# A change to a kernel

A Trainium2 kernel in raw Bass. Each change is traced through the code before it is run; then its result is given, and at the end why.

## The inputs

From the reference program:

~~~python
D_MODEL = 1024
BATCH = 1
SEQ = 512
DEPTH = 2
GRID_W = 64
CTX_LEN = 256
EPS = 1e-6
POOL_WINDOWS = (2, 4, 8, 16)
POOL_GROUPS = len(POOL_WINDOWS)
POOL_GROUP_DIM = D_MODEL // 8
POOL_WIDTH = POOL_GROUPS * POOL_GROUP_DIM
SGU_HEADS = 4
SGU_HEAD_DIM = D_MODEL // 8
SGU_WIDTH = SGU_HEADS * SGU_HEAD_DIM
CHUNK = 128
AB_IN = 2 * POOL_WIDTH + 3 * SGU_WIDTH
AB_MIX = POOL_WIDTH + SGU_WIDTH
FNET_HEADS = 4
FNET_HEAD_DIM = D_MODEL // 8
FNET_WIDTH = FNET_HEADS * FNET_HEAD_DIM
MLA_HEADS = 8
QK_NOPE = 64
QK_ROPE = 32
V_DIM = 64
Q_LORA = D_MODEL // 4
KV_LORA = D_MODEL // 8
MLA_WIDTH = MLA_HEADS * V_DIM
CD_IN = 2 * FNET_WIDTH + Q_LORA + KV_LORA + QK_ROPE + MLA_WIDTH
CD_MIX = FNET_WIDTH + MLA_WIDTH
ROPE_AXIS = QK_ROPE // 2
ROPE_BASE = 10000.0
Q_BLOCK = 128
ALPHA = (2 * DEPTH) ** 0.25
BETA = (8 * DEPTH) ** -0.25
N_EVEN = (DEPTH + 1) // 2
N_ODD = DEPTH // 2
DEPTH_2 = 1
MEM_LEN = 256
NEG_INF = -1e30
CONV_WIDTH = 512
CONV_KERNEL = 31
NSA_HEADS = 8
def setup_inputs(seed=0):
    out = dict(first_inputs(seed))
    for name, value in second_inputs(seed + 1).items():
        if name != "x":
            out[name + "_2"] = value
    return out
def setup_inputs(seed=0):
    import zlib
    import numpy as np
    out = dict(_drawn_inputs(seed))
    spreads = {}
    factors = {'ctx': 8.0,
     'c_ctx': 8.0,
     'ab_b_mod': 8.0,
     'ab_pool_scale': 8.0,
     'ab_sgu_b': 8.0,
     'ab_ln_b': 5.016,
     'cd_b_mod': 8.0,
     'cd_q_norm': 8.0,
     'cd_kv_norm': 8.0,
     'cd_w_q_up': 8.0,
     'cd_w_kv_up': 4.739,
     'cd_ln_b': 4.885,
     'mix_norm_g_2': 6.101,
     'conv_dw_b_2': 3.562,
     'conv_ln_g_2': 6.211,
     'conv_ln_b_2': 7.481,
     'cmp_pos_2': 8.0,
     'cmp_b1_2': 8.0,
     'cmp_b2_2': 8.0,
     'mem_q_norm_g_2': 8.0,
     'mem_kv_norm_g_2': 8.0,
     'peer_norm_g_2': 8.0,
     'peer_w_q_2': 4.14,
     'peer_sub_keys_2': 4.157,
     'peer_u_2': 4.603,
     'peer_v_2': 4.144,
     'final_norm_g_2': 2.823}
    for name, (base, spread) in spreads.items():
        noise = np.random.default_rng([zlib.crc32(name.encode()), seed]).standard_normal(out[name].shape)
        drawn = base * np.exp(spread * noise) if base else spread * noise
        out[name] = __import__('jax').numpy.asarray(drawn.astype(out[name].dtype))
    for name, factor in factors.items():
        out[name] = (out[name] * factor).astype(out[name].dtype)
    return out
~~~

## The kernel

This version passes the check below. Parts that the changes do not touch are left out, as marked.

~~~python
import numpy as np
import concourse.bass as bass
from concourse import mybir
from contextlib import ExitStack
D, L, LC, P = 1024, 512, 256, 128
T = L + LC
KC = D // P
EPS = 1e-6
ALPHA = 4 ** 0.25
NEG = -1e30
SEGS = [(0, L), (L, LC)]
POOL_WINDOWS = (2, 4, 8, 16)
HEADS, QK, DV = 8, 96, 64
N_CMP = 31
TAPS = 31
# ... lines 16 to 32 left out
    def turn(self, n, avoid=()):
        out = []
        for _ in range(n):
            while self.next in avoid:
                self.next = (self.next + 1) % 8
            out.append(self.take(self.next))
            self.next = (self.next + 1) % 8
        return out
    def align(self):
        self.next = 0
def build(nc, a, out):
# ... lines 44 to 50 left out
    with ctx:
        def sem(name):
            return ctx.enter_context(nc.semaphore(name))
        KB = 256
        arena = ctx.enter_context(nc.sbuf_tensor("arena", [P, 195 * KB + 64], fp32))
# ... lines 56 to 61 left out
        def area(kb, *shape, dt=None):
            n = int(np.prod(shape))
            v = arena[:, int(kb * KB):int(kb * KB) + n]
            if dt is not None:
                v = v.bitcast(dt)
            if len(shape) == 2:
                v = v.rearrange("p (a b) -> p a b", b=shape[1])
            elif len(shape) == 3:
                v = v.rearrange("p (a b c) -> p a b c", b=shape[1], c=shape[2])
            elif len(shape) == 4:
                v = v.rearrange("p (a b c d) -> p a b c d", b=shape[1], c=shape[2], d=shape[3])
            return v
# ... lines 74 to 99 left out
        MODR_AB = area(144, 3 * D)
        MODR_CD = area(96, 3 * D)
        KT = area(96, HEADS, T)
        QT = area(120, HEADS, L)
# ... lines 104 to 112 left out
        CQ = area(164, 2, L)
# ... lines 114 to 116 left out
        WQUP = area(177, 2, 768)
        WKVUP = area(183, D)
        ROPE = area(187, 2, L)
        RTMP = area(191, L)
        NEWTON = ctx.enter_context(nc.sbuf_tensor("newton", [P, 1024], fp32))
# ... lines 122 to 127 left out
        RROT = area(195, 32)
        QN = area(96, 4, L)
        QR = area(104, 4, L)
        KC2 = area(112, 2, 2, L)
        KS = area(120, L)
        KW = area(122, L)
        VSW = area(124, 4, 256)
        CMPW1 = area(128, 2, 16, P)
        UC = area(144, 4, L + TAPS - 1)
# ... lines 137 to 145 left out
        RMAT = area(182, P)
# ... lines 147 to 150 left out
        VCT = area(184, P)
        RS2 = area(185, L)
        PC = area(187, 4, 32)
        PTC = area(188, L)
        P2 = area(72, 2, L)
        PT2 = area(76, 2, L)
        SB2 = area(169, 4, L)
        SQ2 = area(72, 4, L)
        TMP2 = area(88, 2, L)
        ANG = area(190, L)
        ANK = area(192, L)
        POSI = area(188, L, dt=i32)
        MEMT = area(128, KC, LC)
        MEMSQ = area(136, KC, LC)
        MK = area(112, KC, LC)
        MV = area(120, 2, D)
        MQ = area(128, KC, L)
        MO = area(144, KC, L)
        MP = area(160, 2, LC)
        MPT = area(162, 2, LC)
        RSM = area(192, LC)
        HTT = area(96, 4, D)
        HNT = area(112, 4, D)
# ... lines 174 to 176 left out
        HNC = area(176, D)
# ... lines 178 to 180 left out
        UROW = [area(kb, D) for kb in (48, 52, 56, 60, 64, 68, 180, 184)]
        VPLACES = [16 * (b % RING) for b in range(N_BLOCKS - 3, N_BLOCKS)] + [128]
        VROW = [area(kb + 4 * i, D) for kb in VPLACES for i in range(4)]
# ... lines 184 to 192 left out
        cond = sm(16).rearrange("p (k s) -> p k s", s=2)
# ... lines 194 to 232 left out
        names = """w_used small_loaded inputs_loaded const_ready dve_step cond_ready mod_ab_ready mod_cd_ready
            h1_dve h1_act x_scaled sgu_stats sgu_var sgu_sqrt vn_ready ug_ready ab_const_loaded residual
            centered squared rstd_ready scaled norm_ready h_ready fft_const_loaded mla_const_loaded
            lora_sq lora_ready k_rope_ready p_max p_ready pt_used nsa_const_loaded pos_loaded angles cos_sin rooted
# ... lines 237 to 240 left out
        S = {n: sem(n) for n in names}
# ... lines 242 to 244 left out
        def bank(j, n=512, lo=0, p0=0, p1=P):
            return psum[p0:p1, j[0] * 512 + lo:j[0] * 512 + lo + n]
        def claim(pe, j):
            if j[1] > 1:
                pe.wait_ge(bank_free[j[0]], j[1] - 1)
        def done(ins, j):
            ins.then_inc(bank_full[j[0]], 1)
        def full(eng, j):
            eng.wait_ge(bank_full[j[0]], j[1])
        def freed(ins, j):
            ins.then_inc(bank_free[j[0]], 1)
        def read_out(eng, jobs):
            last = {}
            for b, n in jobs:
                last[b] = max(n, last.get(b, 0))
            for b, n in last.items():
                eng.wait_ge(bank_free[b], n)
        J = Jobs()
        j_mod_ab_rows = J.turn(6)
        j_mod_ab = J.turn(1)
        j_ab_tok = J.turn(12)
        j_ab_feat = J.turn(24)
        j_pool = J.turn(8)
        j_poolw = J.turn(8)
# ... lines 269 to 276 stand in the diff
        j_kr = J.turn(2)
        j_fin = J.turn(4)
        j_fg = J.turn(4)
        j_dg = J.turn(4)
        j_lora = J.turn(3)
        j_dft1 = J.turn(8)
# ... lines 283 to 292 stand in the diff
        j_o1 = [None] * 4
        for i in range(N1):
            j_s1[i] = J.take(2 * (i % 2))
            j_pt1[i] = J.take(4)
# ... lines 297 to 302 left out
        j_ln_cd = [mean_cd, J.turn(1)]
        j_pos += J.turn(1)
        j_rms_mix = J.turn(1)
        j_ca = J.turn(4)
# ... lines 307 to 315 stand in the diff
        HEAD2 = [(jj, g) for jj in range(4) for g in range(2)]
        ITEMS2 = [(hh, qt, br) for hh in range(8) for qt in range(4) for br in range(2)]
        j_cs = [None] * 8
        j_cpt = [None] * 8
# ... lines 320 to 322 left out
        for hh in range(8):
# ... lines 324 to 327 left out
            if hh == 1:
                j_rms_mem = [J.take(5)]
# ... lines 330 to 392 left out
        def _(pe):
# ... lines 394 to 398 left out
            def feat(j, w, src, lo, n, m=P, ready=None):
                claim(pe, j)
                kc = KC
                for k in range(kc):
                    if ready is not None:
# ... lines 404 to 415 stand in the diff
                read_out(pe, jobs)
                claim(pe, job)
                for c in range(24):
                    ins = nc.tensor.transpose(bank(job, 2, 2 * c), mod_rows[0:2, c * P:(c + 1) * P], ident[0:2, 0:2])
                done(ins, job)
            def release_block(job):
                pe.wait_ge(bank_full[job[0]], job[1])
                pe.sem_inc(S["w_used"], 1)
            def sum_step(job, src, lo, n, k, kc=KC):
                if k == 0:
                    claim(pe, job)
                ins = mm(bank(job, n), ones[:, :], src[:, k, lo:lo + n], start=(k == 0), stop=(k == kc - 1))
                if k == kc - 1:
                    done(ins, job)
            def output(name, jobs, src, segs, step):
                for c in range(8):
                    if c % 4 == 0:
                        w = weights(name, c // 4)
                    for s, (lo, n) in enumerate(segs):
                        feat(jobs[len(segs) * c + s], w[:, c % 4, :, :], src, lo, n)
                    if c % 4 == 3:
                        release_block(jobs[len(segs) * c + len(segs) - 1])
# ... lines 438 to 441 left out
            def norm_sum(job, src, lo, n, kc, ready, r0):
                claim(pe, job)
                for k in range(kc):
                    pe.wait_ge(ready, r0 + k + 1)
                    ins = mm(bank(job, n), ones[:, :], src[:, k, lo:lo + n], start=(k == 0), stop=(k == kc - 1))
                done(ins, job)
# ... lines 448 to 450 left out
            modulation_rows("ab_mod", j_mod_ab_rows)
            modulation_columns(j_mod_ab_rows, j_mod_ab[0], MODR_AB)
            pe.wait_ge(S["h1_dve"], KC)
            pe.wait_ge(S["h1_act"], KC)
            for half in range(2):
                w = weights("ab_in", half)
                for t in range(6):
                    j = j_ab_tok[6 * half + t]
# ... lines 459 to 463 left out
            for b in range(3):
                w = weights("ab_in", 2 + b)
                for c in range(4):
                    for s, (lo, n) in enumerate(SEGS):
# ... lines 468 to 471 left out
            for g in range(4):
                for s, (tiles, first) in enumerate(((4, 0), (2, 4))):
                    j = j_pool[2 * g + s]
                    claim(pe, j)
                    for t in range(tiles):
                        src = [q for q in (t - 1, t, t + 1) if 0 <= q < tiles]
                        for q in src:
                            m = 3 if q == t - 1 else 4 if q == t + 1 else (0 if t == 0 else 2 if t == tiles - 1 else 1)
                            ins = mm(bank(j, P, t * P), A_tok[:, first + q, g * P:(g + 1) * P], POOLM[:, g, m, :],
                                     start=(q == src[0]), stop=(q == src[-1]))
                    done(ins, j)
            for g in range(4):
                for s, (lo, n) in enumerate(SEGS):
# ... lines 485 to 489 left out
            for h in range(4):
                for s, (tiles, first) in enumerate(((4, 0), (2, 4))):
# ... lines 492 to 497 left out
                    done(ins, j)
            read_out(pe, j_poolw + j_sgu)
            def ab_mean(c):
                for s, (lo, n) in enumerate(SEGS):
# ... lines 502 to 510 stand in the diff
                feat(j_cq[c], w[:, c, :, :], H, 0, L, ready=0 if c == 0 else None)
            pe.wait_ge(S["h_ready"], 16)
            for s, (lo, n) in enumerate(SEGS):
                feat(j_ckv[s], w[:, 2, :, :], H, lo, n)
            for s, (lo, n) in enumerate(SEGS):
                feat(j_kr[s], w[:, 3, :, :], H, lo, n, m=32)
            release_block(j_kr[1])
            for b, jobs in ((1, j_fin), (2, j_fg), (3, j_dg)):
                w = weights("cd_in", b)
                for c in range(4):
                    feat(jobs[c], w[:, c, :, :], H, 0, L)
                release_block(jobs[3])
# ... lines 523 to 526 left out
            for s, (lo, n) in enumerate(SEGS):
# ... lines 528 to 550 left out
                for k in range(4):
                    ins = mm(bank(j_fnet[m]), FNETW[:, k, m * P:(m + 1) * P], SPEC[:, k, :], start=(k == 0), stop=(k == 3))
                done(ins, j_fnet[m])
            read_out(pe, j_kr)
            pe.wait_ge(S["mla_const_loaded"], 48)
# ... lines 556 to 561 stand in the diff
                    claim(pe, j)
                    done(mm(bank(j, n), WKVUP[:, hp * P:(hp + 1) * P], CKV[:, lo:lo + n], start=True, stop=True), j)
# ... lines 564 to 584 stand in the diff
                j = j_pt1[i]
                claim(pe, j)
                pe.wait_ge(S["p_ready"], i + 1)
                for kt in range(6):
                    ins = nc.tensor.transpose(bank(j, P, kt * P), PB[:, i % 2, kt * P:(kt + 1) * P], ident[:, :])
                done(ins, j)
            def values1(i):
                h, qt = divmod(i, 4)
# ... lines 593 to 597 left out
                for kt in range(6):
                    ins = mm(bank(jo, P, qt * P, p0=r, p1=r + 64), VT[:, kt, h * 64:(h + 1) * 64],
# ... lines 600 to 630 left out
            norm_sum(j_rms_mix[0], SQ, 0, L, KC, S["squared"], 24)
            for b, jobs in ((0, j_ca), (1, j_cb), (2, j_q2), (3, j_k2)):
                w = weights("in2", b)
                for c in range(4):
                    feat(jobs[c], w[:, c, :, :], H, 0, L, ready=16 if (b, c) == (0, 0) else None)
# ... lines 636 to 654 stand in the diff
                for lp in range(16):
                    src = KC2[:, kv, :, 2 * lp:2 * lp + 16 * (N_CMP - 1) + 1:16]
                    ins = mm(bank(j, 2 * N_CMP), CMPW1[:, kv, lp, :], src, start=(lp == 0), stop=(lp == 15))
                done(ins, j)
            read_out(pe, j_hid)
            claim(pe, j_kct[0])
            for g in range(2):
                ins = mm(bank(j_kct[0], N_CMP, p0=64 * g, p1=64 * g + 64), CMPW2[:, 0, :], HD[:, 0, N_CMP * g:N_CMP * (g + 1)],
# ... lines 663 to 665 left out
            for g in range(2):
                mm(bank(j_vct[0], 64, 64 * g, p1=N_CMP), ones[0:1, 0:N_CMP], rows[0:1, 512:576], start=True, stop=False)
                ins = mm(bank(j_vct[0], 64, 64 * g, p1=N_CMP), HD[:, 1, N_CMP * g:N_CMP * (g + 1)], CMPW2[:, 1, :],
                         start=False, stop=True)
            done(ins, j_vct[0])
            read_out(pe, j_v2 + j_kct + j_vct + j_qr2 + j_kr2)
            def cmp_scores(hh):
# ... lines 673 to 676 left out
                for qt in range(4):
                    ins = mm(bank(j, P, P * qt), QN[r:r + 64, jj, qt * P:(qt + 1) * P], KCT[r:r + 64, :],
                             start=True, stop=True)
                done(ins, j)
            def cmp_transpose(hh):
# ... lines 682 to 684 left out
                for qt in range(4):
                    ins = nc.tensor.transpose(bank(j, P, qt * P, p1=N_CMP), PC[:, qt, 0:N_CMP], ident[:, :])
                done(ins, j)
            def cmp_values(hh):
# ... lines 689 to 693 left out
                mm(bank(jo, L, p0=64 * g, p1=64 * g + 64), VCT[0:N_CMP, 64 * g:64 * g + 64], PTC[0:N_CMP, :],
                   start=True, stop=False).then_inc(S["cmp_pt_used"], 1)
            def scores2(i):
                hh, qt, br = ITEMS2[i]
                jj, g = HEAD2[hh]
                r, n = 64 * g, (qt + 1) * P
                j = j_s2[i]
                claim(pe, j)
                src = KW if br else KS
                q = QR[r:r + 64, jj, qt * P:(qt + 1) * P]
                done(mm(bank(j, n), q, src[r:r + 64, 0:n], start=True, stop=True), j)
            def transpose2(i):
                hh, qt, br = ITEMS2[i]
# ... lines 707 to 709 left out
                for kt in range(qt + 1):
                    ins = nc.tensor.transpose(bank(j, P, kt * P), P2[:, i % 2, kt * P:(kt + 1) * P], ident[:, :])
                done(ins, j)
            def values2(i):
                hh, qt, br = ITEMS2[i]
# ... lines 715 to 717 left out
                for kt in range(qt + 1):
                    ins = mm(bank(jo, P, qt * P, p0=64 * g, p1=64 * g + 64), VSW[:, kt, P * br + 64 * g:P * br + 64 * g + 64],
                             PT2[:, i % 2, kt * P:(kt + 1) * P], start=False, stop=(i % 8 == 7 and kt == qt))
# ... lines 721 to 729 left out
            for i in range(64):
# ... lines 731 to 742 left out
                if i == 10:
                    norm_sum(j_rms_mem[0], MEMSQ, 0, LC, KC, S["mem_sq"], 0)
# ... lines 745 to 747 left out
            for b in range(2):
                w = weights("mem_k", b)
                for c in range(4):
                    feat(j_mk[4 * b + c], w[:, c, :, :], MEMT, 0, LC)
# ... lines 752 to 776 left out
            def scores3(i):
                h, qt = divmod(i, 4)
                j = j_s3[i]
                claim(pe, j)
                for c in range(2):
                    ins = mm(bank(j, LC), MQ[:, 2 * h + c, qt * P:(qt + 1) * P], MK[:, 2 * h + c, :], start=(c == 0), stop=(c == 1))
# ... lines 783 to 790 left out
            def values3(i):
                h, qt = divmod(i, 4)
                if qt == 0:
# ... lines 794 to 796 left out
                for c in range(2):
                    jo = j_o3[h][c]
                    for kt in range(2):
                        ins = mm(bank(jo, P, qt * P), MV[:, kt, h * 256 + c * P:h * 256 + (c + 1) * P],
                                 MPT[:, i % 2, kt * P:(kt + 1) * P], start=(kt == 0), stop=(kt == 1))
                    if qt == 3:
                        done(ins, jo)
                if qt == 3:
# ... lines 805 to 822 left out
            def token_major(jobs, src):
                for t in range(4):
                    for q in range(2):
                        j = jobs[2 * t + q]
                        claim(pe, j)
                        for m in range(4):
                            ins = nc.tensor.transpose(bank(j, P, m * P), src[:, 4 * q + m, t * P:(t + 1) * P], ident[:, :])
# ... lines 830 to 861 left out
            for jobs in j_sc:
                read_out(pe, jobs)
# ... lines 864 to 877 left out
        def _(act):
            fn = nc.scalar.activation
            def copy_out(j, dst, n=512, func=ACT.Copy, p0=0, p1=P, free=True, lo=0):
                full(act, j)
# ... lines 882 to 891 stand in the diff
            for k in range(KC):
                fn(H[:, k, L:T], X[:, k, L:T], ACT.Identity, bias=mod_ab[:, k, 1:2], scale=mod_ab[:, 8 + k, 1:2])\
                    .then_inc(S["h1_act"], 1)
            act.wait_ge(S["h1_dve"], KC)
# ... lines 896 to 898 left out
            for t in range(6):
                copy_out(j_ab_tok[t], A_tok[:, t, :])
            for t in range(6):
                copy_out(j_ab_tok[6 + t], V_tok[:, t, :])
            for c in range(4):
                for s, (lo, n) in enumerate(SEGS):
                    copy_out(j_ab_feat[2 * c + s], GA[:, c, lo:lo + n], n, ACT.Silu)
            for c in range(4):
                for s, (lo, n) in enumerate(SEGS):
                    copy_out(j_ab_feat[16 + 2 * c + s], GB[:, c, lo:lo + n], n, ACT.Silu)
            act.wait_ge(S["sgu_var"], 24)
            fn(sgu_rstd[:, :], mv[:, :, 1], ACT.Sqrt, bias=eps_col[:, :]).then_inc(S["sgu_sqrt"], 1)
            def squares(dst, src, lo, n, kc, ready=None, r0=0):
                for k in range(kc):
                    if ready is not None:
                        act.wait_ge(ready, r0 + k + 1)
                    fn(dst[:, k, lo:lo + n], src[:, k, lo:lo + n], ACT.Square).then_inc(S["squared"], 1)
            def root(j, dst, n):
                read_out(act, [j])
                fn(dst, NEWTON[:, 0:n], ACT.Sqrt).then_inc(S["rooted"], 1)
            def gain_bias(lo, n, g, b, kc, buf, r0):
                for k in range(kc):
                    act.wait_ge(S["scaled"], r0 + k + 1)
                    fn(buf[:, k, lo:lo + n], buf[:, k, lo:lo + n], ACT.Identity, bias=vc(b, k), scale=vc(g, k))\
# ... lines 923 to 932 stand in the diff
                copy_out(j_cq[c], CQ[:, c, :])
            for s, (lo, n) in enumerate(SEGS):
                copy_out(j_ckv[s], CKV[:, lo:lo + n], n)
            for s, (lo, n) in enumerate(SEGS):
                copy_out(j_kr[s], KR[0:32, lo:lo + n], n, p1=32)
            read_out(act, j_cq + j_ckv)
            for c in range(2):
                fn(CQSQ[c][:, :], CQ[:, c, :], ACT.Square).then_inc(S["lora_sq"], 1)
            fn(LSQ[:, :], CKV[:, :], ACT.Square).then_inc(S["lora_sq"], 1)
            for c in range(4):
                copy_out(j_fin[c], F_IN[:, c, :])
            for jobs, dst in ((j_fg, FG), (j_dg, DG)):
                for c in range(4):
                    copy_out(jobs[c], dst[:, c, :], func=ACT.Silu)
            root(j_lora[0], RSQ[:, :], L)
            root(j_lora[1], RSKV[:, 0:L], L)
            root(j_lora[2], RSKV[:, L:T], LC)
            for n in range(8):
                t, hp = divmod(n, 2)
                copy_out(j_dft1[n], FAB[:, t, 2 * hp:2 * hp + 2, :].rearrange("p a b -> p (a b)"))
# ... lines 953 to 966 stand in the diff
                         accum_out=rsum[:, i % 8:i % 8 + 1])
                freed(ins, j)
            def pt_out(i0, i, j, dst, n, ring=2):
                if i >= ring:
                    act.wait_ge(S["pt_used"], i0 + i - ring + 1)
                copy_out(j, dst, n)
            def after(i, jobs):
                if i >= 2:
                    full(act, jobs[i - 2])
            for i in range(N1 + 1):
                if i < N1:
                    after(i, j_pt1)
                    soft_exp(i, PB[:, i % 2, :], T, QK ** -0.5, j_s1[i])
# ... lines 980 to 991 left out
            for c in range(4):
                copy_out(j_ca[c], CA[:, c, :])
            for c in range(4):
                copy_out(j_cb[c], SB2[:, c, :], func=ACT.Sigmoid)
            for c in range(4):
                copy_out(j_q2[c], QN[:, c, :])
            for kv in range(2):
                j = j_k2[kv]
                for g in range(2):
                    copy_out(j, KC2[0:64, kv, g, :], p0=64 * g, p1=64 * g + 64, free=False)
                    copy_out(j, KC2[64:128, kv, g, 0:L - 1], n=L - 1, lo=1, p0=64 * g, p1=64 * g + 64, free=(g == 1))
            copy_out(j_k2[2], KS[:, :])
            copy_out(j_k2[3], KW[:, :])
            for t in range(4):
                copy_out(j_v2[t], VSW[:, t, :], 256, free=False)
                copy_out(j_v2[t], gates_tok[:, t, :], 24, ACT.Sigmoid, lo=256)
            for kv in range(2):
                read_out(act, [j_pos[kv]])
                full(act, j_hid[kv])
                freed(fn(HD[:, kv, 0:2 * N_CMP], bank(j_hid[kv], 2 * N_CMP), ACT.Gelu_apprx_tanh,
# ... lines 1012 to 1014 left out
            freed(fn(KCT[:, 0:N_CMP], bank(j_kct[0], N_CMP), ACT.Identity, bias=vc("cmp_b2")), j_kct[0])
            copy_out(j_vct[0], VCT[0:N_CMP, :], P, p1=N_CMP)
# ... lines 1017 to 1019 left out
            def cmp_pt(hh):
                if hh:
                    act.wait_ge(S["cmp_pt_used"], hh)
                copy_out(j_cpt[hh], PTC[0:N_CMP, :], p1=N_CMP)
            for i in range(65):
# ... lines 1025 to 1032 left out
                if i >= 1:
# ... lines 1034 to 1036 left out
                    copy_out(j_pt2[i - 1], PT2[:, (i - 1) % 2, 0:n], n)
# ... lines 1038 to 1045 left out
                    if i == 12:
                        root(j_rms_mem[0], RSM[:, :], LC)
            squares(SQ2, CACC, 0, L, 4, S["centered"], 24)
            for c in range(4):
                copy_out(j_mk[c], MK[:, c, :], LC)
            root(j_ln_cv[1][0], RS2[:, :], L)
            for c in range(4, 8):
                copy_out(j_mk[c], MK[:, c, :], LC)
# ... lines 1054 to 1061 left out
            for b in range(2):
                for t in range(2):
                    copy_out(j_mv[2 * b + t], MV[:, t, 512 * b:512 * b + 512])
            for c in range(8):
                copy_out(j_mq[c], MQ[:, c, :])
            i0 = N1 + 64
            for i in range(17):
                if i < 16:
                    after(i, j_pt3)
                    act.wait_ge(S["p_max"], i0 + i + 1)
                    ins = fn(MP[:, i % 2, :], bank(j_s3[i], LC), ACT.Exp, bias=nmx[:, i % 8:i % 8 + 1], scale=0.0625,
                             accum_out=rsum[:, i % 8:i % 8 + 1])
                    freed(ins, j_s3[i])
                if i >= 1:
                    if i >= 3:
                        act.wait_ge(S["pt_used"], i0 + i - 2)
                    copy_out(j_pt3[i - 1], MPT[:, (i - 1) % 2, :], LC)
                    if i % 4 == 0:
                        for c in range(2):
                            copy_out(j_o3[i // 4 - 1][c], MO[:, 2 * (i // 4 - 1) + c, :])
# ... lines 1082 to 1134 left out
            fn(frt[:, :], fsq[:, :], ACT.Sqrt, bias=eps_col[:, :], scale=1.0 / D).then_inc(S["fin_sqrt"], 1)
        @block.vector
        def _(dve):
# ... lines 1138 to 1143 left out
            def newton(r, var, tmp):
                link(v.scalar_tensor_tensor(out=tmp, in0=var, scalar=-0.5, in1=r, op0=ALU.mult, op1=ALU.mult))
                link(v.tensor_tensor(tmp, tmp, r, ALU.mult))
                return v.scalar_tensor_tensor(out=r, in0=tmp, scalar=1.5, in1=r, op0=ALU.add, op1=ALU.mult)
            v.memset(eps_col[:, :], EPS)
            v.memset(ones[:, :], 1.0).then_inc(S["const_ready"], 1)
            def modulation(job, bias, dst, ready):
                full(dve, job)
                ins = v.tensor_tensor(dst[:, :, :], bank(job, 48).rearrange("p (c s) -> p c s", s=2),
                                      vc(bias, 0, 24).rearrange("p (c o) -> p c o", o=1).to_broadcast([P, 24, 2]), ALU.add)
                freed(ins, job)
                read_out(dve, [job])
                v.tensor_scalar(dst[:, 8:16, :], dst[:, 8:16, :], 1.0, None, ALU.add).then_inc(ready, 1)
# ... lines 1157 to 1160 left out
            for k in range(KC):
                v.tensor_scalar(H[:, k, 0:L], X[:, k, 0:L], mod_ab[:, 8 + k, 0:1], mod_ab[:, k, 0:1], ALU.mult, ALU.add)\
# ... lines 1163 to 1167 left out
            for c in range(4):
                for s, (lo, n) in enumerate(SEGS):
                    j = j_ab_feat[8 + 2 * c + s]
                    full(dve, j)
                    freed(v.tensor_copy(U1[:, c, lo:lo + n], bank(j, n)), j)
# ... lines 1173 to 1177 left out
            link(v.tensor_scalar(sgu_var[:, :], mv[:, :, 1], EPS, None, ALU.add))
            link(newton(sgu_rstd[:, :], sgu_var[:, :], sgu_tmp[:, :]))
# ... lines 1180 to 1185 left out
            for i in range(8):
# ... lines 1187 to 1190 left out
                freed(v.tensor_copy(D1[:, g, lo:lo + n], bank(j, n)), j)
            read_out(dve, j_ab_feat[0:8])
            for i in range(8):
# ... lines 1194 to 1197 left out
                freed(v.scalar_tensor_tensor(out=GA[:, g, lo:lo + n], in0=bank(j, n), scalar=vc("pool_scale", g),
                                             in1=GA[:, g, lo:lo + n], op0=ALU.mult, op1=ALU.mult), j)
            dve.wait_ge(S["ug_ready"], 4)
            for i in range(8):
# ... lines 1202 to 1205 left out
                freed(v.tensor_tensor(GB[:, h, lo:lo + n], bank(j, n), GB[:, h, lo:lo + n], ALU.mult), j)
            dve.wait_ge(S["x_scaled"], KC)
            for c in range(8):
                for s, (lo, n) in enumerate(SEGS):
                    j = j_ab_out[2 * c + s]
                    full(dve, j)
                    freed(v.scalar_tensor_tensor(out=X[:, c, lo:lo + n], in0=bank(j, n), scalar=mod_ab[:, 16 + c, s:s + 1],
                                                 in1=X[:, c, lo:lo + n], op0=ALU.mult, op1=ALU.add), j)
            counts = {"centered": 0, "rooted": 0, "rstd": 0, "scaled": 0, "h": 0}
            def center(j, buf, lo, n, kc, size):
                full(dve, j)
                for k in range(kc):
                    ins = v.scalar_tensor_tensor(out=buf[:, k, lo:lo + n], in0=bank(j, n), scalar=-1.0 / size,
                                                 in1=buf[:, k, lo:lo + n], op0=ALU.mult, op1=ALU.add)
                    ins.then_inc(S["centered"], 1)
# ... lines 1221 to 1237 stand in the diff
                counts["scaled"] += kc
            def rms_apply(rs, gain, src, dst, n, kc=KC):
                for k in range(kc):
                    v.scalar_tensor_tensor(out=dst[:, k, 0:n], in0=src[:, k, 0:n], scalar=vc(gain, k), in1=rs,
# ... lines 1242 to 1244 left out
            for s, (lo, n) in enumerate(SEGS):
                center(j_ln_ab[0][s], X, lo, n, KC, D)
            for s, (lo, n) in enumerate(SEGS):
                invert(j_ln_ab[1][s], RS1[:, lo:lo + n], D, n)
# ... lines 1249 to 1251 left out
            for s, (lo, n) in enumerate(SEGS):
                for k in range(KC):
                    dve.wait_ge(S["norm_ready"], KC * s + k + 1)
                    v.tensor_scalar(H[:, k, lo:lo + n], X[:, k, lo:lo + n], mod_cd[:, 8 + k, s:s + 1],
                                    mod_cd[:, k, s:s + 1], ALU.mult, ALU.add).then_inc(S["h_ready"], 1)
# ... lines 1257 to 1259 left out
            invert(j_lora[0], RSQ[:, :], 256)
            invert(j_lora[1], RSKV[:, 0:L], P)
            invert(j_lora[2], RSKV[:, L:T], P, LC)
            for c in range(2):
                v.scalar_tensor_tensor(out=CQ[:, c, :], in0=CQ[:, c, :], scalar=vc("q_norm", c), in1=RSQ[:, :],
# ... lines 1265 to 1269 left out
            for m in range(4):
                j = j_fnet[m]
                full(dve, j)
                freed(v.tensor_tensor(FG[:, m, :], bank(j), FG[:, m, :], ALU.mult), j)
# ... lines 1274 to 1276 left out
            link(v.tensor_tensor(RTMP[0:32, :], bank(j, p1=32), ROPE[0:32, 1, :], ALU.mult))
            link(v.tensor_tensor(KR[0:32, 0:L], KR[0:32, 0:L], ROPE[0:32, 0, :], ALU.mult))
            freed(v.tensor_tensor(KR[0:32, 0:L], KR[0:32, 0:L], RTMP[0:32, :], ALU.add), j)
            read_out(dve, [j])
            for h in range(8):
                j = j_qrr[h]
                full(dve, j)
                link(v.tensor_tensor(RTMP[64:96, :], bank(j, p0=64, p1=96), ROPE[64:96, 1, :], ALU.mult))
                link(v.tensor_tensor(QT[64:96, h, :], QT[64:96, h, :], ROPE[64:96, 0, :], ALU.mult))
                freed(v.tensor_tensor(QT[64:96, h, :], QT[64:96, h, :], RTMP[64:96, :], ALU.add), j)
# ... lines 1287 to 1301 left out
            row_max(0, j_s1[0], T, QK ** -0.5)
            row_max(1, j_s1[1], T, QK ** -0.5)
            for i in range(N1):
                normalise(i, j_s1[i], PB[:, i % 2, :])
                if i + 2 < N1:
                    row_max(i + 2, j_s1[i + 2], T, QK ** -0.5)
                if i % 8 == 1 and i > 1:
                    j = j_o1[i // 8 - 1]
                    full(dve, j)
                    freed(v.tensor_tensor(DG[:, i // 8 - 1, :], bank(j), DG[:, i // 8 - 1, :], ALU.mult), j)
            j = j_o1[3]
            full(dve, j)
            freed(v.tensor_tensor(DG[:, 3, :], bank(j), DG[:, 3, :], ALU.mult), j)
            dve.wait_ge(S["residual"], KC)
            for c in range(8):
                j = j_cd_out[c]
                full(dve, j)
                freed(v.scalar_tensor_tensor(out=X[:, c, 0:L], in0=bank(j), scalar=mod_cd[:, 16 + c, 0:1],
                                             in1=X[:, c, 0:L], op0=ALU.mult, op1=ALU.add), j)
            read_out(dve, j_cd_out)
            center(j_ln_cd[0][0], X, 0, L, KC, D)
            invert(j_ln_cd[1][0], RS2[:, :], D)
# ... lines 1324 to 1333 left out
            link(v.tensor_scalar(ANK[:, :], ANG[:, :], 1.0 / TWO_PI, MAGIC, ALU.mult, ALU.add))
            link(v.tensor_scalar(ANK[:, :], ANK[:, :], MAGIC, None, ALU.subtract))
            for c in (c1, c2, c3):
                link(v.scalar_tensor_tensor(out=ANG[:, :], in0=ANK[:, :], scalar=-c, in1=ANG[:, :], op0=ALU.mult, op1=ALU.add))
# ... lines 1338 to 1340 left out
            link(v.scalar_tensor_tensor(out=ANK[:, :], in0=ANK[:, :], scalar=-TWO_PI, in1=ANG[:, :], op0=ALU.mult, op1=ALU.add))
            link(v.tensor_scalar(ANK[:, :], ANK[:, :], np.pi / 2, None, ALU.add))
            v.tensor_scalar(ANK[:, :], ANK[:, :], PI, -PI, ALU.min, ALU.max).then_inc(S["angles"], 1)
            dve.wait_ge(S["norm_ready"], 24)
            invert(j_rms_mix[0], RS2[:, :], D)
            rms_apply(RS2[:, :], "mix_g", X, H, L)
            for kv in range(2):
                j = j_pos[kv]
                full(dve, j)
                freed(v.tensor_tensor(cmp_bias[:, kv:kv + 1], bank(j, 1), vc("cmp_b1", kv), ALU.add), j)
            conv = [0]
            def conv_taps(n):
                for _ in range(n):
                    if conv[0] == 4 * TAPS:
                        return
                    tap, c = divmod(conv[0], 4)
                    src = UC[:, c, tap:tap + L]
                    w = vec[:, vcol["conv_w"] + c * TAPS + tap:vcol["conv_w"] + c * TAPS + tap + 1]
                    if tap == 0:
                        if c == 0:
                            dve.wait_ge(S["uc_ready"], 4)
                            dve.wait_ge(S["conv_pad"], 1)
                        ins = v.tensor_scalar(CACC[:, c, :], src, w, vc("conv_b", c), ALU.mult, ALU.add)
                    else:
                        dve.wait_ge(S["conv_tap"], conv[0] - 3)
                        ins = v.scalar_tensor_tensor(out=CACC[:, c, :], in0=src, scalar=w, in1=CACC[:, c, :],
                                                     op0=ALU.mult, op1=ALU.add)
                    conv[0] += 1
                    if tap == TAPS - 1:
# ... lines 1370 to 1376 stand in the diff
                dst = QR[:, n_, :] if n_ < 4 else raw
                tmp = TMP2[:, n_ % 2, :]
                full(dve, j)
                link(v.tensor_tensor(tmp, bank(j), SIN[:, :], ALU.mult))
                link(v.tensor_tensor(dst, raw, COS[:, :], ALU.mult))
                freed(v.tensor_tensor(dst, dst, tmp, ALU.add), j)
                read_out(dve, [j])
            def cmp_shift(hh):
# ... lines 1385 to 1390 left out
                freed(v.tensor_tensor(pc, s3, CMASK[:, :, 0:N_CMP], ALU.add), j)
# ... lines 1392 to 1406 left out
            def masked_max(i):
                c, n, j = i % 8, (ITEMS2[i][1] + 1) * P, j_s2[i]
                full(dve, j)
                freed(v.tensor_tensor_reduce(out=SM[:, i % 2, 0:n], in0=bank(j, n), in1=MASK[:, L - n:L], scale=1.0, scalar=-3.0e38,
                                             op0=ALU.add, op1=ALU.max, accum_out=mx[:, c:c + 1]), j)
                read_out(dve, [j])
                v.tensor_scalar(nmx[:, c:c + 1], mx[:, c:c + 1], -0.125, None, ALU.mult).then_inc(S["p_max"], 1)
            read_out(dve, j_v2)
# ... lines 1415 to 1419 left out
            for i in range(64):
                hh, qt, br = ITEMS2[i]
                jj, g = HEAD2[hh]
                head = 4 * g + jj
                dve.wait_ge(S["p_exp"], i + 1)
                normalise(N1 + i, None, P2[:, i % 2, 0:(qt + 1) * P], gates_tok[:, qt, 3 * head + 1 + br:3 * head + 2 + br])
                if i + 2 < 64:
# ... lines 1427 to 1434 stand in the diff
                                           op0=ALU.mult, op1=ALU.mult).then_inc(S["mem_ready"], 1)
                if i % 8 == 7 and i < 63:
                    cmp_normalise(hh + 1)
                if i % 16 == 1 and i > 1:
                    j = j_o2[i // 16 - 1]
                    full(dve, j)
                    freed(v.tensor_copy(OATT[:, i // 16 - 1, :], bank(j)), j)
            j = j_o2[3]
            full(dve, j)
            freed(v.tensor_copy(OATT[:, 3, :], bank(j)), j)
            dve.wait_ge(S["conv_y"], 4)
            center(j_ln_cv[0][0], CACC, 0, L, 4, 512)
            invert(j_ln_cv[1][0], RS2[:, :], 512)
            scale(RS2[:, :], CACC, 0, L, 4)
            for c in range(8):
                j = j_out2[c]
                full(dve, j)
                freed(v.tensor_tensor(X[:, c, 0:L], bank(j), X[:, c, 0:L], ALU.add), j)
            invert(j_rms_mq[0], RS2[:, :], D)
            rms_apply(RS2[:, :], "memq_g", X, H, L)
            i0 = N1 + 64
            row_max(i0, j_s3[0], LC, 0.0625)
            row_max(i0 + 1, j_s3[1], LC, 0.0625)
            for i in range(16):
                normalise(i0 + i, j_s3[i], MP[:, i % 2, :])
                if i + 2 < 16:
                    row_max(i0 + i + 2, j_s3[i + 2], LC, 0.0625)
            for c in range(8):
                j = j_mo[c]
                full(dve, j)
                freed(v.tensor_tensor(X[:, c, 0:L], bank(j), X[:, c, 0:L], ALU.add), j)
            invert(j_rms_pe[0], RS2[:, :], D)
# ... lines 1467 to 1490 left out
            def best_keys(n, p):
# ... lines 1492 to 1495 left out
                if p == 1:
                    chained(v.tensor_copy(tidf[:, :], tidx[:, :]), n)
                    chained(v.tensor_tensor(CAND[:, :, :], along_j(tval[:, 0:16]), along_k(tval[:, 16:32]), ALU.add), n)
# ... lines 1499 to 1505 left out
            def experts(n):
                for p, pf in enumerate((paf, pbf)):
# ... lines 1508 to 1510 left out
                chained(v.scalar_tensor_tensor(out=exf[:, 0:16], in0=exf[:, 0:16], scalar=float(P), in1=exf[:, 16:32],
                                            op0=ALU.mult, op1=ALU.add), n)
# ... lines 1513 to 1526 left out
            def dot4(n, q):
                dve.wait_ge(u_full[q], n * 64 + 64)
                for e in range(4 * q, 4 * q + 4):
                    v.tensor_tensor_reduce(out=UROW[e % 8][:, :], in0=UROW[e % 8][:, :], in1=HNC[:, :], scale=1.0, scalar=0.0,
                                           op0=ALU.mult, op1=ALU.add, accum_out=dots[:, e:e + 1]).then_inc(S["u_dotted"], 1)
# ... lines 1532 to 1537 left out
            def add_y(n):
                dve.wait_ge(S["y_full"], n + 1)
                h = HTT[:, bass.ds(n % 4, 1), :].rearrange("p o b -> p (o b)")
                v.tensor_tensor(h, psum[:, 0:1024], h, ALU.add).then_inc(S["y_free"], 1)
            def turn(n, add=True, ahead=True):
                normed(n)
                dot4(n, 0)
                if ahead:
                    best_keys(n + 2, 0)
                dot4(n, 1)
                if ahead:
                    best_keys(n + 2, 1)
                dot4(n, 2)
                if ahead:
                    best_pairs(n + 2)
                dot4(n, 3)
                weigh(n, first=not add)
                if add:
                    add_y(n - 1)
                if ahead:
                    experts(n + 2)
# ... lines 1559 to 1580 left out
        def _(pool):
            g = nc.gpsimd
            def load(dst, name, ready):
                pool.dma_start(dst, a[name]).then_inc(S[ready], 16)
# ... lines 1585 to 1606 left out
            for h in range(8):
                g.tensor_copy(KT[64:96, h, :], KR[0:32, :]).then_inc(S["k_rope_ready"], 1)
# ... lines 1609 to 1615 left out
            g.memset(UC[:, :, 0:TAPS - 1], 0.0).then_inc(S["conv_pad"], 1)
            read_out(pool, j_ca + j_cb)
            for c in range(4):
                g.tensor_tensor(UC[:, c, TAPS - 1:], CA[:, c, :], SB2[:, c, :], ALU.mult).then_inc(S["uc_ready"], 1)
# ... lines 1620 to 1644 left out
            def gathers(n, half, ahead=True):
                indices(v_idx[half], n).then_inc(S["v_idx_ready"], 1)
                if ahead:
                    pool.wait_ge(S["idx_ready"], n + 2)
                    indices(u_idx[1 - half], n + 1).then_inc(S["u_idx_ready"], 1)
# ... lines 1650 to 1679 left out
        lo, hi = np.clip(t - w // 2, 0, L), np.clip(t + w - w // 2, 0, L)
# ... lines 1681 to 1787 left out
~~~

## The check

Each version is built for the chip and then run in the instruction-level simulator with its race detector on. The run must end, and the outputs must be finite and agree with the reference within bounds. A version can fail by a data race, a semaphore race, a deadlock, NaN or inf, wrong values, a read of memory that it has not written, or a refusal by the build. The simulator fills memory that was never written with NaN and refuses most reads of bytes that still belong to an earlier tile. The race detector takes semaphore waits and drains, with what follows from them, as order. Queue order serves between TensorE's matmuls and transposes, except in the row-tile case below; on another engine it does not order a compute instruction's write after an earlier compute instruction's read, whatever the distance. It also counts as data races, when nothing orders them, two engines on one PSUM bank and 32-partition quadrant, reads included; two matmuls from different row tiles of one tiling mode into one bank and quadrant; and two Pool instructions in which different Q7 cores both read or both write the same 16 partitions, the cores being counted from each operand's start partition. A wait on an engine's compute instruction covers its earlier compute instructions. Most reads of SBUF or PSUM bytes last written under another tensor's name are refused, padding included.

## Change 1, to the kernel above

~~~diff
--- before.py
+++ after.py
@@ -269,8 +269,9 @@
         j_sgu = J.turn(8)
         mean_ab = J.turn(2)
         j_ab_out = J.turn(16, [j[0] for j in mean_ab])
-        j_mod_cd_rows = J.turn(6, [j[0] for j in mean_ab])
+        j_mod_cd_rows = J.turn(4, [j[0] for j in mean_ab])
         j_ln_ab = [mean_ab, J.turn(2)]
+        j_mod_cd_rows += J.turn(2)
         j_mod_cd = J.turn(1)
         j_cq = J.turn(2)
         j_ckv = J.turn(2)
@@ -283,10 +284,13 @@
         j_dft2 = J.turn(4)
         j_fnet = J.turn(4)
         j_krr = J.turn(1)
+        j_qup, j_qrr = J.turn(1), []
+        for h in range(1, 8):
+            j_qup += J.turn(1)
+            j_qrr += J.turn(1)
+        j_qrr += J.turn(1)
         j_kup = J.turn(8)
         j_vup = J.turn(6)
-        j_qup = J.turn(8)
-        j_qrr = J.turn(8)
         N1 = 32
         j_s1 = [None] * N1
         j_pt1 = [None] * N1
@@ -307,9 +311,10 @@
         j_cb = J.turn(4)
         j_q2 = J.turn(4)
         j_k2 = J.turn(4)
-        j_v2 = J.turn(4)
+        j_v2 = J.turn(2)
         j_qr2 = J.turn(4)
         j_kr2 = J.turn(2)
+        j_v2 += J.turn(2)
         j_hid = J.turn(2)
         j_kct = J.turn(1)
         j_vct = J.turn(1)
@@ -404,12 +409,14 @@
                         pe.wait_ge(S["h_ready"], ready + k + 1)
                     ins = mm(bank(j, n, p1=m), w[:, k, 0:m], src[:, k, lo:lo + n], start=(k == 0), stop=(k == kc - 1))
                 done(ins, j)
-            def modulation_rows(name, jobs):
-                for b in range(6):
+            def modulation_rows(name, jobs, blocks=range(6)):
+                for b in blocks:
                     w = weights(name, b)
                     claim(pe, jobs[b])
                     for k in range(KC):
-                        ins = mm(bank(jobs[b], p1=2), cond[:, k, :], w[:, :, k, :], start=(k == 0), stop=(k == KC - 1))
+                        for half in range(2):
+                            ins = mm(bank(jobs[b], 256, 256 * half, 64 * half, 64 * half + 2), cond[:, k, :],
+                                     w[:, 2 * half:2 * half + 2, k, :], start=(k == 0), stop=(k == KC - 1))
                     done(ins, jobs[b])
                     release_block(jobs[b])
             def modulation_columns(jobs, job, mod_rows):
@@ -502,9 +509,10 @@
                     read_out(pe, [j_ab_out[2 * c + s]])
                     sum_step(j_ln_ab[0][s], X, lo, n, c)
             output("ab_out", j_ab_out, MIX1, SEGS, ab_mean)
-            modulation_rows("cd_mod", j_mod_cd_rows)
+            modulation_rows("cd_mod", j_mod_cd_rows, range(0, 4))
             for s, (lo, n) in enumerate(SEGS):
                 norm_sum(j_ln_ab[1][s], SQ, lo, n, KC, S["squared"], KC * s)
+            modulation_rows("cd_mod", j_mod_cd_rows, range(4, 6))
             modulation_columns(j_mod_cd_rows, j_mod_cd[0], MODR_CD)
             w = weights("cd_in", 0)
             for c in range(2):
@@ -556,6 +564,18 @@
             claim(pe, j_krr[0])
             done(mm(bank(j_krr[0], L, p1=32), RROT[0:32, 0:32], KR[0:32, 0:L], start=True, stop=True), j_krr[0])
             pe.wait_ge(S["lora_ready"], 4)
+            def rotary_partner(h):
+                read_out(pe, [j_qup[h]])
+                claim(pe, j_qrr[h])
+                done(mm(bank(j_qrr[h], p0=64, p1=96), RROT[64:96, 0:32], QT[64:96, h, :], start=True, stop=True), j_qrr[h])
+            for h in range(8):
+                claim(pe, j_qup[h])
+                for k in range(2):
+                    ins = mm(bank(j_qup[h], p1=QK), WQUP[:, k, h * QK:(h + 1) * QK], CQ[:, k, :], start=(k == 0), stop=(k == 1))
+                done(ins, j_qup[h])
+                if h:
+                    rotary_partner(h - 1)
+            rotary_partner(7)
             for hp in range(4):
                 for s, (lo, n) in enumerate(SEGS):
                     j = j_kup[2 * hp + s]
@@ -564,21 +584,14 @@
             for t in range(6):
                 claim(pe, j_vup[t])
                 done(mm(bank(j_vup[t]), CKV[:, t * P:(t + 1) * P], WKVUP[:, 512:1024], start=True, stop=True), j_vup[t])
-            for h in range(8):
-                claim(pe, j_qup[h])
-                for k in range(2):
-                    ins = mm(bank(j_qup[h], p1=QK), WQUP[:, k, h * QK:(h + 1) * QK], CQ[:, k, :], start=(k == 0), stop=(k == 1))
-                done(ins, j_qup[h])
-            for h in range(8):
-                read_out(pe, [j_qup[h]])
-                claim(pe, j_qrr[h])
-                done(mm(bank(j_qrr[h], p0=64, p1=96), RROT[64:96, 0:32], QT[64:96, h, :], start=True, stop=True), j_qrr[h])
-            pe.wait_ge(S["k_rope_ready"], 8)
-            read_out(pe, j_kup + j_vup + j_qrr)
+            read_out(pe, j_kup + j_vup)
             def scores1(i):
                 h, qt = divmod(i, 4)
                 j = j_s1[i]
                 claim(pe, j)
+                if qt == 0:
+                    pe.wait_ge(S["k_rope_ready"], h + 1)
+                    read_out(pe, [j_qrr[h]])
                 mm(bank(j), QT[0:QK, h, qt * P:(qt + 1) * P], KT[0:QK, h, 0:512], start=True, stop=True)
                 done(mm(bank(j, 256, 512), QT[0:QK, h, qt * P:(qt + 1) * P], KT[0:QK, h, 512:T], start=True, stop=True), j)
             def transpose1(i):
@@ -636,19 +649,20 @@
                 release_block(jobs[3])
             w = weights("in2", 4)
             for t in range(4):
+                if t == 2:
+                    read_out(pe, j_q2 + j_k2)
+                    for c in range(4):
+                        claim(pe, j_qr2[c])
+                        done(mm(bank(j_qr2[c]), RMAT[:, :], QN[:, c, :], start=True, stop=True), j_qr2[c])
+                    for c, src in enumerate((KS, KW)):
+                        claim(pe, j_kr2[c])
+                        done(mm(bank(j_kr2[c]), RMAT[:, :], src[:, :], start=True, stop=True), j_kr2[c])
                 j = j_v2[t]
                 claim(pe, j)
                 for k in range(KC):
                     ins = mm(bank(j, 384), H[:, k, t * P:(t + 1) * P], w[:, 0:3, k, :], start=(k == 0), stop=(k == KC - 1))
                 done(ins, j)
             release_block(j)
-            read_out(pe, j_q2 + j_k2)
-            for c in range(4):
-                claim(pe, j_qr2[c])
-                done(mm(bank(j_qr2[c]), RMAT[:, :], QN[:, c, :], start=True, stop=True), j_qr2[c])
-            for c, src in enumerate((KS, KW)):
-                claim(pe, j_kr2[c])
-                done(mm(bank(j_kr2[c]), RMAT[:, :], src[:, :], start=True, stop=True), j_kr2[c])
             for kv in range(2):
                 j = j_hid[kv]
                 claim(pe, j)
@@ -882,10 +896,14 @@
                 ins = fn(dst, bank(j, n, lo, p0, p1), func)
                 if free:
                     freed(ins, j)
+            def modulation_rows_out(job, b, dst):
+                for half in range(2):
+                    col = b * 512 + 256 * half
+                    copy_out(job, dst[0:2, col:col + 256], 256, p0=64 * half, p1=64 * half + 2, free=(half == 1), lo=256 * half)
             act.wait_ge(S["small_loaded"], 48)
             fn(cond[:, :, :].rearrange("p k s -> p (k s)"), vc("cond", 0, 16), ACT.Silu).then_inc(S["cond_ready"], 1)
             for b in range(6):
-                copy_out(j_mod_ab_rows[b], MODR_AB[0:2, b * 512:(b + 1) * 512], p1=2)
+                modulation_rows_out(j_mod_ab_rows[b], b, MODR_AB)
             act.wait_ge(S["inputs_loaded"], 16)
             act.wait_ge(S["mod_ab_ready"], 1)
             act.wait_ge(S["const_ready"], 1)
@@ -923,10 +941,12 @@
                         .then_inc(S["norm_ready"], 1)
             for s, (lo, n) in enumerate(SEGS):
                 squares(SQ, X, lo, n, KC, S["centered"], KC * s)
-            for b in range(6):
-                copy_out(j_mod_cd_rows[b], MODR_CD[0:2, b * 512:(b + 1) * 512], p1=2)
+            for b in range(4):
+                modulation_rows_out(j_mod_cd_rows[b], b, MODR_CD)
             for s, (lo, n) in enumerate(SEGS):
                 root(j_ln_ab[1][s], RS1[:, lo:lo + n], n)
+            for b in range(4, 6):
+                modulation_rows_out(j_mod_cd_rows[b], b, MODR_CD)
             for s, (lo, n) in enumerate(SEGS):
                 gain_bias(lo, n, "ab_ln_g", "ab_ln_b", KC, X, KC * s)
             for c in range(2):
@@ -953,14 +973,14 @@
             for h in range(4):
                 copy_out(j_dft2[h], SPEC[:, h, :])
             full(act, j_fnet[3])
+            for h in range(8):
+                copy_out(j_qup[h], QT[0:QK, h, :], p1=QK)
             for hp in range(4):
                 for s, (lo, n) in enumerate(SEGS):
                     copy_out(j_kup[2 * hp + s], KT[0:64, 2 * hp, lo:lo + n], n, p1=64, free=False)
                     copy_out(j_kup[2 * hp + s], KT[0:64, 2 * hp + 1, lo:lo + n], n, p0=64, p1=P)
             for t in range(6):
                 copy_out(j_vup[t], VT[:, t, :])
-            for h in range(8):
-                copy_out(j_qup[h], QT[0:QK, h, :], p1=QK)
             def soft_exp(i, buf, n, scale, j):
                 act.wait_ge(S["p_max"], i + 1)
                 ins = fn(buf, bank(j, n), ACT.Exp, bias=nmx[:, i % 8:i % 8 + 1], scale=scale,
@@ -1221,17 +1241,20 @@
                 counts["centered"] += kc
                 dve.wait_ge(S["centered"], counts["centered"])
                 freed(v.tensor_copy(spare_col[:, :], bank(j, 1)), j)
-            def invert(j, rs, size, n=L):
+            def variance(j, size, n):
                 full(dve, j)
-                var = NEWTON[:, 0:n]
-                freed(v.tensor_scalar(var, bank(j, n), 1.0 / size, EPS, ALU.mult, ALU.add), j)
+                freed(v.tensor_scalar(NEWTON[:, 0:n], bank(j, n), 1.0 / size, EPS, ALU.mult, ALU.add), j)
                 read_out(dve, [j])
+            def inverse(rs, n):
                 counts["rooted"] += 1
                 dve.wait_ge(S["rooted"], counts["rooted"])
                 link(v.reciprocal(rs, rs))
-                newton(rs, var, NEWTON[:, 512:512 + n]).then_inc(S["rstd_ready"], 1)
+                newton(rs, NEWTON[:, 0:n], NEWTON[:, 512:512 + n]).then_inc(S["rstd_ready"], 1)
                 counts["rstd"] += 1
                 dve.wait_ge(S["rstd_ready"], counts["rstd"])
+            def invert(j, rs, size, n=L):
+                variance(j, size, n)
+                inverse(rs, n)
             def scale(rs, buf, lo, n, kc):
                 for k in range(kc):
                     v.tensor_tensor(buf[:, k, lo:lo + n], buf[:, k, lo:lo + n], rs, ALU.mult).then_inc(S["scaled"], 1)
@@ -1370,7 +1393,7 @@
                         ins.then_inc(S["conv_y"], 1)
                     else:
                         ins.then_inc(S["conv_tap"], 1)
-            conv_taps(4 * TAPS)
+            conv_taps(4 * TAPS - 32)
             dve.wait_ge(S["cos_sin"], 2)
             for n_, j in enumerate(j_qr2 + j_kr2):
                 raw = QN[:, n_, :] if n_ < 4 else (KS, KW)[n_ - 4][:, :]
@@ -1427,8 +1450,12 @@
                     masked_max(i + 2)
                 if i % 8 == 5 and i < 56:
                     cmp_shift(hh + 1)
+                if i % 4 < 3:
+                    conv_taps(1)
                 if i == 11:
-                    invert(j_rms_mem[0], RSM[:, :], D, LC)
+                    variance(j_rms_mem[0], D, LC)
+                if i == 14:
+                    inverse(RSM[:, :], LC)
                 if 16 <= i < 16 + KC:
                     k = i - 16
                     v.scalar_tensor_tensor(out=MEMT[:, k, :], in0=MEMT[:, k, :], scalar=vc("memkv_g", k), in1=RSM[:, :],
~~~

### Trace

1. Hunks in order, without judgement.
 - Job table: `j_mod_cd_rows` becomes 4 + 2 around `j_ln_ab[1]`; `j_qup`/`j_qrr` interleave ahead of `j_kup`/`j_vup`; `j_v2` becomes 2 + 2 around `j_qr2`, `j_kr2`.
 - `modulation_rows`: two 256-column matmuls at partitions 0 and 64, plus a `blocks` argument; the call for cd_mod is split around `norm_sum`.
 - PE: q up and `rotary_partner` move before k/v up; the waits on `k_rope_ready` and `j_qrr` move into `scores1`.
 - PE: qr2/kr2 matmuls move between v2 tiles 1 and 2.
 - ACT: `modulation_rows_out`, a split cd row copy, q copies before k copies.
 - DVE: `invert` splits into `variance` and `inverse`; 32 conv taps move into the 64-item loop; the memory norm splits over i = 11 and 14.

2. Is the two-half modulation legal? `bank(jobs[b], 256, 256 * half, 64 * half, 64 * half + 2)` writes quadrants 0 and 2 with K = 128, a single row tile. The Trainium skill's PSUM page clears written-bits per bank and 32-partition quadrant, so `start` at k = 0 in one half leaves the other half's bits alone. `w[:, 2*half:2*half+2, k, :]` is 2 × 128 = 256 columns. ACT reads both halves and `free=(half == 1)` frees after the second; a wait on that instruction covers the first. This closes.

3. Do the cd row jobs match execution? The turns before `mean_ab` sum to 6+1+12+24+8+8+8 = 67, so the next bank is 3 and the means take 3, 4. Sixteen ab_out jobs over 5, 6, 7, 0, 1, 2 end on 0. Rows 0..3 take 1, 2, 5, 6, the variances 7, 0, rows 4, 5 take 1, 2, columns take 3. PE issues exactly rows 0..3, `norm_sum`, rows 4..5, columns. ACT drains rows 0..3 before `root`, so rows 4 and 5 can claim banks 1 and 2. The roots need DVE variances, which need `norm_sum` and, for the second, ACT's first root. There is no cycle.

4. Do q jobs match? The table gives qup0, qup1, qrr0, qup2, qrr1, ..., qup7, qrr6, qrr7. PE runs qup0, qup1, `rotary_partner(0)`, ..., `rotary_partner(6)`, `rotary_partner(7)`. With base b, qrr3 returns to b and needs qup0's ACT copy, which stands early in ACT's queue; qrr4 on b+2 needs DVE's release of qrr0. Neither needs k up.

5. Does `scores1` read finished bytes? `read_out(pe, j_kup + j_vup)` covers all eight banks, kup alone having eight jobs. Each kup claim needed the preceding qup/qrr job in its bank freed. `read_out(pe, [j_qrr[h]])` and `k_rope_ready >= h + 1` cover QT's and KT's rows 64..95. The unclaimed second bank of the scores is covered by the same read_out. Constant loads over WKVUP may wait on a job whose position changed; those lines are left out and are not guessed at.

6. Deferred conv taps: 124 - 32 = 92 run first. Slots with `i % 4 < 3` number 48, so the remaining 32 end at i = 42. Tap 92 waits for `conv_tap` 89, the count that includes tap 88; the last, 123, waits for 120, the number of taps that increment `conv_tap`. `conv_y` reaches 4 before `dve.wait_ge(S["conv_y"], 4)`. PE's wait for conv_y is in a left-out line, so its place is not judged.

7. Memory norm: `variance` at i = 11 writes NEWTON[0:256], ACT's root stands at its i = 12, `inverse` at DVE i = 14 waits for it. Printed operations between them do not write NEWTON. RSM is first used at i = 16, after the `rstd_ready` wait.

8. v2 order: PE does v2[0], v2[1], qr2[0..3], kr2[0..1], v2[2], v2[3]. Banks from base b are b, b+1, then b+2..b+7, then b, b+1. ACT frees v2[0] and v2[1] through the gate copies, so no slot cycle appears there. hid on b+2, b+3 now needs DVE's release of qr2[0], qr2[1], which needs `cos_sin`; ACT's Sin lines are left out.

9. What did qr2's completion formerly imply? All four v2 matmul groups stood before it on PE, so `full(dve, j)` for qr2[0] ordered DVE after the last read of H. Now v2[2] and v2[3] still read `H[:, k, t * P:(t + 1) * P]`, t = 2, 3, after qr2. DVE's first write past that wait is `tmp = TMP2[:, n_ % 2, :]`, with `TMP2 = area(88, 2, L)`, KiB 88..92. Does H lie there?

10. H's definition is left out, but occupancy constrains it. H and X each need 8 × 768 × 4 = 24 KiB. UROW starts at 48 and the V places take multiples of 16 by ring plus 128, which points to weights in 0..48. The arena is 195 KiB and NEWTON another 4 KiB, against about 208 KiB usable, so neither 24 KiB buffer fits outside the arena. X lives from start to end: 96..136 is taken by KT and QT, P2/PT2 take 72..80, CQ takes 164..168, UC takes 144..152.5. With SB2 at 169..177 and WQUP, WKVUP and ROPE from 177 to 191 taken too, the remaining 24 KiB range is 48..72, for X.

11. During the in2 products H must avoid QN 96..104, KC2 112..120, KS, KW, VSW up to 128, CMPW1 128..144, UC, SB2 169..177 and X. The range left is 72..96. P2 at 72 is consistent: DVE's `read_out(dve, j_v2)` comes before that loop's work.

12. With H at 72, chunk k starts at 72 + 3k KiB. Chunk 5 starts at 87, and its columns 256..511 are KiB 88..90 minus the final KiB, that is 88..89. v2[2] reads columns 256..383 and v2[3] 384..511 of that chunk. TMP2[0] covers 88..90, so the n_ = 0 write hits both. TMP2[1], 90..92, is exactly columns 0..511 of chunk 6, hit at n_ = 1.

13. Does another wait order them? Before the write DVE waits on `conv_tap`, `cos_sin` and bank_full of qr2[0]; none follows v2[2] or v2[3]. `read_out(dve, j_v2)` comes only after the rotary loop. The 92 taps probably delay DVE in time, but elapsed time is not order to the detector. For n_ = 0 and 1 the reads of H and the writes of TMP2 are unordered. The kr2 writes to KS and KW do follow their own matmuls and close.

14. Weighing: the modulation, q, conv and norm changes close on printed lines, apart from the left-out waits. The v2 split removes the order between H's last reads and TMP2's first writes. The placement of H is inferred by elimination, and it meets the race on every schedule. The forecast is a data race in SBUF between PE reading H and DVE writing TMP2.

Verdict before the run: it fails with a data race (chance of passing: 12 in 100).

### Result

The version failed with a data race.

~~~text
RaceCondition: Single-core race (core 0)
READ(arena) without proper synchronization with prior op WRITE(arena) which is DVE instruction #539, but this READ is only synchronized with DVE instructions through #446.
Prior Instruction I-7021 : DVE TensorTensor wait:S[bank_full0]>=41 out=[dt.float32@arena_set+22528:[[49984, 128], [1, 512]]] in=[dt.float32@psum_set:[[4096, 128], [1, 512]], dt.float32@arena_set+45824:[[49984, 128], [1, 512]]] op=AluOpType.mult  update:S[dve_step]++1
Current Instruction I-2483 :  PE Matmult out=[dt.float32@psum_set+3072:[[4096, 128], [1, 384]]] in=[dt.float32@arena_set+8832:[[49984, 128], [1024, 3], [1, 128]], dt.float32@arena_set+22528:[[49984, 128], [1, 128]]] start_tensor_calc=False stop_tensor_calc=False tile_size=(128, 128) tile_position=(0, 0) 
~~~

## Trying a fix

Steps 9, 12 and 13 hold. DVE #539, after `bank_full0>=41`, writes TMP2 at 22528 = 88 × 256. The Matmult reads 18432 + 5 × 768 + 256 = 22528, `j_v2[2]` with k = 5. DVE needs completion of `j_v2[3]`, which covers both deferred tiles.

~~~diff
--- before.py
+++ after.py
@@ -1396,4 +1396,5 @@
             conv_taps(4 * TAPS - 32)
             dve.wait_ge(S["cos_sin"], 2)
+            full(dve, j_v2[3])
             for n_, j in enumerate(j_qr2 + j_kr2):
                 raw = QN[:, n_, :] if n_ < 4 else (KS, KW)[n_ - 4][:, :]
~~~

A wait on the last `j_v2` group covers every earlier PE read of H, so both TMP2 halves become safe. `j_v2[2]` and `j_v2[3]` need only ACT's copies of the first two tiles, while `j_hid` comes later on PE, so no cycle appears. Later PE jobs on that bank complete after the counted increment. The remaining risk is a hidden fault in the delayed conv taps, whose `conv_y` wait on PE is left out, or in the q reorder. Chance of passing: 83 in 100.

The patched version passed the check.

The run confirms that `full(dve, j_v2[3])` removes the race; the patched version was not run on a chip. It cures the fault, giving up the overlap of DVE's rotary loop with the last two v2 tiles. "need only ACT's copies of the first two tiles" is false: `read_out(pe, j_q2 + j_k2)` and the `j_qr2`, `j_kr2` claims also stand ahead on PE. The conv and q hunks were not tested alone.

## Why change 1 failed

A scratch write over a matmul's operand is safe only when it is ordered after that matmul; queue order on PE protects nothing on DVE that waits for an earlier PE job. In the original kernel all four v2 groups preceded the rotary matmuls, so DVE's wait covered H.

A chip could be harmed (not run): the Trainium skill's page "Trainium Architecture — The Big Picture" calls unsynchronised access by independent engines to the same memory a real hazard. Whether the 92 conv taps ahead of the write on DVE would delay it past the reads was not measured.

The trace in hindsight. Step 9 decided it by asking what completion of the first rotary matmul formerly implied. Steps 12 and 13 placed the clash at chunk 5 of `j_v2[2]` against TMP2[0], which the message bears out.

Step 6 is false in "the remaining 32 end at i = 42": ten groups of four give 30 taps through i = 39, so taps 31 and 32 fall at i = 40 and 41. This does not affect the finding.

Steps 10 and 11 inferred H's place by elimination because its definition is left out; the reported offset agrees with H at 72. Step 10 cannot hold as written: the `UROW` buffers fill 48..72, where it puts X, so X cannot both lie there and live to the end. H's place does not suffer from this. The left-out waits named in steps 5, 6 and 8 stay unread, though the patched version passed with those edits in place.

To carry over. When matmuls are hoisted ahead of others on PE, check what their completion used to imply for other engines: a scratch buffer laid over an operand of the matmuls left behind loses its protection unless another wait orders its writes.
